# A change to a kernel

A Trainium2 kernel in Tile for eight cores. Each change is traced through the code before it is run; then its result is given, and at the end why.

## The inputs

From the reference program:

~~~python
D_MODEL = 1024
BATCH = 1
SEQ = 1024
DEPTH = 1
CHUNK = 64
A_HEADS = 8
A_EXPAND = 128
A_FDIM = A_HEADS * A_EXPAND
A_IDIM = D_MODEL
A_HEAD_I = A_IDIM // A_HEADS
B_EXPAND = 2
B_INNER = B_EXPAND * D_MODEL
B_HEADDIM = 64
B_HEADS = B_INNER // B_HEADDIM
B_GROUPS = 4
B_HG = B_HEADS // B_GROUPS
B_STATE = 128
B_CONV = 4
B_CONV_DIM = B_INNER + 2 * B_GROUPS * B_STATE
D_FF = -(-8 * D_MODEL // (3 * 256)) * 256
ALPHA = (2.0 * DEPTH) ** 0.25
BETA = (8.0 * DEPTH) ** -0.25
LN_EPS = 1e-5
RMS_EPS = 1e-6
IN_SPLITS = (A_FDIM, A_FDIM, A_IDIM, A_IDIM, B_INNER, B_CONV_DIM, B_HEADS, D_MODEL, D_MODEL)
IN_DIM = sum(IN_SPLITS)
kernel_name = "hybrid_hgrn2_mamba2_deepnorm_adaln"
F32 = jnp.float32
_first_inputs = setup_float32
_narrow_inputs = setup_float32
~~~

The reference program's inputs, by name, type and shape, before any split over the cores:

~~~text
x: bfloat16 [1, 1024, 1024]
c: bfloat16 [1, 1024]
w_ada: bfloat16 [1, 1024, 6144]
b_ada: bfloat16 [1, 6144]
w_in: bfloat16 [1, 1024, 11296]
hgrn_lb: bfloat16 [2, 1024]
hgrn_gnorm: bfloat16 [1, 128]
ssm_conv_w: bfloat16 [1, 4, 3072]
ssm_conv_b: bfloat16 [1, 3072]
ssm_dt_bias: bfloat16 [1, 32]
ssm_a_log: bfloat16 [1, 32]
ssm_d: bfloat16 [1, 32]
ssm_norm: bfloat16 [1, 2048]
w_branch_a: bfloat16 [1, 1024, 1024]
w_branch_b: bfloat16 [1, 2048, 1024]
w_o: bfloat16 [1, 1024, 1024]
ln1_g: bfloat16 [1, 1024]
ln1_b: bfloat16 [1, 1024]
w_ffn_gate: bfloat16 [1, 1024, 2816]
w_ffn_up: bfloat16 [1, 1024, 2816]
w_ffn_down: bfloat16 [1, 2816, 1024]
ln2_g: bfloat16 [1, 1024]
ln2_b: bfloat16 [1, 1024]
~~~

## The kernel

This version passes the check below.

~~~python
import concourse.bass as bass
from concourse import mybir
from concourse.libnrt import ArmIdentity
from concourse.replica_groups import get_dma_mask_from_physical
from concourse.kernels.custom_comms.operand import DstId, remote_transfer
BF = mybir.dt.bfloat16
F32 = mybir.dt.float32
AF = mybir.ActivationFunctionType
OP = mybir.AluOpType
ENG = mybir.EngineType
ALL = [list(range(8))]
by_logical = {a.logical: a.pa for a in (ArmIdentity(k, n=128) for k in range(128))}
ALPHA = 2.0 ** 0.25
KB = 1024
def input_shard_spec():
    return {}
def bc(ap, axis, n):
    a = ap.unsqueeze(axis)
    s = list(a.shape)
    s[axis] = n
    return a.to_broadcast(s)
def kernel(tc, ins, outs):
    with tc.psum_pool(name="ps", bufs=2) as ps, tc.sbuf_pool(name="P", bufs=1) as P, \
            tc.sbuf_pool(name="R", bufs=1) as R, tc.manual_schedule(engines={ENG.Activation, ENG.Pool}):
        body(tc, ins, outs, ps, P, R)
def body(tc, ins, outs, ps, P, R):
    nc = tc.nc
    pid = nc.partition_id()
    V, S, G, T = nc.vector, nc.scalar, nc.gpsimd, nc.tensor
    w_in = ins["w_in"][0].rearrange("(k p) c -> p k c", p=128)
    w_ada = ins["w_ada"][0].rearrange("(k p) c -> p k c", p=128)
    x_in = ins["x"][0]
    grp = pid // 2
    def pj(shape, dt=F32):
        return ps.tile(shape, dt, name="pj", tag="pj", bufs=3)
    def hg(shape, dt=F32):
        return ps.tile(shape, dt, name="hg", tag="hg", bufs=2)
    def ma(shape, dt=F32):
        return ps.tile(shape, dt, name="ma", tag="ma", bufs=3)
    class Region:
        def __init__(self, start):
            self.at = start
        def __call__(self, shape, dt, name, bufs=1):
            n = 4 if dt == F32 else 2
            for d in shape[1:]:
                n *= d
            n = (n + 31) // 32 * 32
            t = [R.tile(shape, dt, name=f"{name}{b}", offset=self.at + b * n) for b in range(bufs)]
            self.at += n * bufs
            return t[0] if bufs == 1 else t
    stream = []
    def load(out, in_, depth=4):
        d = nc.sync.dma_start(out=out, in_=in_)
        if len(stream) >= depth:
            tc.add_manual_dep(d.ins, stream[-depth].ins.name,
                              mybir.DependencyInfo(mybir.DependencyClass.Sync, mybir.DependencyReason.DATA),
                              reason="bounded prefetch")
        stream.append(d)
        return d
    A0, B0, C0 = 0, 60 * KB, 101 * KB + 512
    ra, rb_, rc = Region(A0 + 2 * KB), Region(B0), Region(C0)
    def order(later, earlier):
        tc.add_manual_dep(later.ins, earlier.ins.name,
                          mybir.DependencyInfo(mybir.DependencyClass.NoSync, mybir.DependencyReason.SCHED_ONLY),
                          reason="engine order")
    seq = []
    def D(inst):
        if seq:
            order(inst, seq[-1])
        seq.append(inst)
        return inst
    KALL = 41 * KB + 512
    re_ = Region(C0)
    rt = Region(A0 + 48 * KB)
    grow_d = nc.dram_tensor("grow_d", (32, 128), BF).ap()
    S.preload_act_table_set("silu_and_others")
    cT = P.tile([128, 8], BF, name="cT")
    load(cT[:], ins["c"][0].rearrange("(k p) -> p k", p=128))
    wada = re_([128, 8, 256], BF, "wada")
    xt = [re_([128, 1024], BF, f"xt{i}") for i in range(8)]
    load(xt[0][:], x_in[0:128])
    xo = P.tile([128, 1024], BF, name="xo")
    load(xo[:], x_in[bass.ds(pid * 128, 128), :])
    wadb = R.tile([128, 8, 512], BF, name="wadb", offset=A0 + KALL)
    offa, offb = pid * 256, pid * 512 + 2048
    load(wada[:], w_ada[:, :, bass.ds(offa, 256)])
    bada = P.tile([128, 6], BF, name="bada")
    nc.sync.dma_start(out=bada[:, 0:2], in_=ins["b_ada"][0, bass.ds(offa, 256)].rearrange("(s p) -> p s", p=128))
    nc.sync.dma_start(out=bada[:, 2:6], in_=ins["b_ada"][0, bass.ds(offb, 512)].rearrange("(s p) -> p s", p=128))
    for i in (1, 2):
        load(xt[i][:], x_in[i * 128:(i + 1) * 128], 6)
    identf = P.tile([128, 128], F32, name="identf")
    G.memset(identf[:], 1.0)
    G.affine_select(out=identf[:], in_=identf[:], pattern=[[1, 128]], compare_op=OP.is_equal, fill=0.0, base=0, channel_multiplier=-1)
    ident = P.tile([128, 128], BF, name="ident")
    V.tensor_copy(ident[:], identf[:])
    tri = P.tile([128, 128], BF, name="tri")
    G.memset(tri[:], 1.0)
    G.affine_select(out=tri[:], in_=tri[:], pattern=[[1, 128]], compare_op=OP.is_ge, fill=0.0, base=0, channel_multiplier=-1)
    low = P.tile([128, 128], BF, name="low")
    G.memset(low[:], 1.0)
    G.affine_select(out=low[:], in_=low[:], pattern=[[-1, 128]], compare_op=OP.is_ge, fill=0.0, base=-1, channel_multiplier=1)
    zer = P.tile([128, 128], BF, name="zer")
    V.memset(zer[:], 0.0)
    ones4 = P.tile([128, 4, 128], BF, name="ones")
    V.memset(ones4[:], 1.0)
    ones = ones4[:, 0, :]
    mhalf = P.tile([128, 4], F32, name="mhalf")
    V.memset(mhalf[:], -0.5)
    rmask = R.tile([128, 1024], BF, name="rmask", offset=A0)
    V.memset(rmask[:], 1.0)
    V.memset(rmask[:].rearrange("p (c t) -> p c t", c=8)[:, :, 0:1], 0.0)
    cond = P.tile([128, 8], BF, name="cond")
    S.activation(cond[:], cT[:], AF.Silu)
    last_mm = [None]
    def modulation(w, lo, n, tag, pre=None):
        m = P.tile([128, 8, n + 2 * (pre is not None)], F32, name=f"mod{tag}")
        with tc.collective(replica_groups=ALL, shared_outs=[m[:]], sems=1) as cc:
            own = P.tile([128, m.shape[2]], F32, name=f"mown{tag}")
            if pre:
                pre(own)
            columns(w, lo, n, own)
            inc = cc.remote_dma_broadcast_einops(m[:], own[:], remote_sem=cc.sems[0], repeat="R P F -> S P R F")
            cc.wait_inc(cc.sems[0], inc, acquire=[m[:]])
        return m
    own_done = [None]
    def columns(w, lo, n, own):
        mp = ma([128, n])
        for i in range(n):
            for k in range(8):
                last_mm[0] = T.matmul(mp[:, i:i + 1], w[:, k, i * 128:i * 128 + 128], cond[:, k:k + 1], start=(k == 0), stop=(k == 7))
        own_done[0] = V.tensor_tensor(own[:, 0:n], mp[:], bada[:, lo:lo + n], op=OP.add)
    def keep_warm(n, after):
        p = hg([128, 512])
        for _ in range(n):
            mm = T.matmul(p[:], zer[:], ones4[:].rearrange("p a b -> p (a b)"), start=True, stop=True)
            if after is not None:
                order(mm, after)
        return mm
    def own_stats(own):
        sto = P.tile([128, 2, 6], F32, name="sto")
        for h in range(2):
            D(V.bn_stats(sto[:, h, :], xo[:, h * 512:h * 512 + 512]))
        D(V.bn_aggr(own[:, 2:4], sto[:].rearrange("p a b -> p (a b)")))
        D(V.tensor_scalar_add(own[:, 3:4], own[:, 3:4], 1e-5))
        G.tensor_tensor(own[:, 3:4], own[:, 3:4], mhalf[:, 0:1], op=OP.pow)
    warm = keep_warm(9, None)
    moda = modulation(wada, 0, 2, "a", own_stats)
    keep_warm(6, last_mm[0])
    scp = P.tile([128, 2, 8], F32, name="scp")
    def sh1(k):
        return moda[:, k // 2, k % 2:k % 2 + 1]
    def load_x(i):
        d = load(xt[i][:], x_in[i * 128:(i + 1) * 128], 6)
        tc.add_manual_dep(d.ins, own_done[0].ins.name,
                          mybir.DependencyInfo(mybir.DependencyClass.Sync, mybir.DependencyReason.DATA),
                          reason="exchange first")
    load_x(3)
    load_x(4)
    load_x(5)
    def load_cols(reg, name, off, n):
        t = reg([128, 8, n], BF, name)
        load(t[:], w_in[:, :, bass.ds(off, n)])
        return t
    w_f = load_cols(ra, "w_f", pid * 128 + 1024, 128)
    load_x(6)
    load_x(7)
    w_q = load_cols(ra, "w_q", pid * 128, 128)
    w_id = ra([128, 8, 132], BF, "w_id")
    load(w_id[:, :, 0:128], w_in[:, :, bass.ds(pid * 128 + 2048, 128)])
    load(w_id[:, :, 128:132], w_in[:, :, bass.ds(pid * 4 + 9216, 4)])
    lbr = P.tile([128, 2], BF, name="lbr")
    nc.scalar.dma_start(out=lbr[:], in_=ins["hgrn_lb"][:, bass.ds(pid * 128, 128)].rearrange("r p -> p r"))
    dtb = P.tile([128, 4], BF, name="dtb")
    nc.scalar.dma_start(out=dtb[:], in_=ins["ssm_dt_bias"][0, bass.ds(pid * 4, 4)].partition_broadcast(128))
    alog = P.tile([128, 4], BF, name="alog")
    nc.scalar.dma_start(out=alog[:], in_=ins["ssm_a_log"][0, bass.ds(pid * 4, 4)].partition_broadcast(128))
    bc_off = (pid % 2) * 512 + grp * 128
    w_bc = load_cols(rb_, "w_bc", bc_off + 8192, 128)
    cw = P.tile([128, 3, 4], BF, name="cw")
    cb = P.tile([128, 3], BF, name="cb")
    gn = P.tile([128, 1], BF, name="gn")
    dsk = P.tile([128, 2], BF, name="dsk")
    nw = P.tile([128, 16], BF, name="nw")
    cwv, cbv = ins["ssm_conv_w"][0], ins["ssm_conv_b"][0]
    load(cw[:, 2], cwv[:, bass.ds(bc_off + 2048, 128)].rearrange("k p -> p k"), 6)
    load(cb[:, 2:3], cbv[bass.ds(bc_off + 2048, 128)].rearrange("(p o) -> p o", o=1), 6)
    w_x = load_cols(rb_, "w_x", pid * 256 + 6144, 256)
    load(wadb[:], w_ada[:, :, bass.ds(offb, 512)])
    for j in range(2):
        load(cw[:, j], cwv[:, bass.ds(pid * 256 + j * 128, 128)].rearrange("k p -> p k"), 6)
    load(cb[:, 0:2], cbv[bass.ds(pid * 256, 256)].rearrange("(j p) -> p j", p=128), 6)
    load(gn[:], ins["hgrn_gnorm"][0].rearrange("(p o) -> p o", o=1), 6)
    for j in range(2):
        for hh in range(2):
            load(dsk[hh * 64:hh * 64 + 64, j:j + 1],
                 ins["ssm_d"][0, bass.ds(pid * 4 + 2 * j + hh, 1)].partition_broadcast(64), 6)
    load(nw[:], ins["ssm_norm"][0].rearrange("(k p) -> p k", p=128), 6)
    wo_off = [B0, B0 + 4 * KB]
    w_g = load_cols(rb_, "w_g", pid * 128 + 3072, 128)
    w_z = load_cols(rb_, "w_z", pid * 256 + 4096, 256)
    w_ga = load_cols(rb_, "w_ga", pid * 256 + 9248, 256)
    def finish_stats(st, tag, eps=1e-5):
        mv = P.tile([128, 2], F32, name=f"mv{tag}")
        D(V.bn_aggr(mv[:], st[:].rearrange("p a b -> p (a b)")))
        rs = P.tile([128, 1], F32, name=f"rs{tag}")
        D(V.tensor_scalar_add(rs[:], mv[:, 1:2], eps))
        G.tensor_tensor(rs[:], rs[:], mhalf[:, 0:1], op=OP.pow)
        return mv[:, 0:1], rs
    def half_stats(srcs, tag):
        st = P.tile([128, len(srcs), 6], F32, name=f"bs{tag}")
        for h in range(len(srcs)):
            D(V.bn_stats(st[:, h, :], srcs[h]))
        return st
    uT = [rb_([128, 8, 512], BF, f"uT{h}") for h in range(2)]
    xn = [re_([128, 1024], BF, f"xn{i}") for i in range(8)]
    utp = {}
    tr = [None]
    pre = [(w_f, pj([128, 512])), (w_q, pj([128, 512]))]
    early = [(n, k) for n in range(2) for k in range(8)]
    def utrans(hf, k):
        tp = utp[hf, k] = (ma if k % 2 else hg)([128, 512], BF)
        for i in range(4):
            tr[0] = T.transpose(tp[:, i * 128:(i + 1) * 128], xn[hf * 4 + i][:, k * 128:(k + 1) * 128], ident[:])
    def uevict(hf, k, act):
        utrans(hf, k)
        tp = utp[hf, k]
        if act:
            S.activation(uT[hf][:, k, :], tp[:], AF.Identity, scale=scp[:, 0, k:k + 1], bias=sh1(k))
        else:
            D(V.tensor_scalar(uT[hf][:, k, :], tp[:], scp[:, 0, k:k + 1], sh1(k), op0=OP.mult, op1=OP.add))
    nmr = P.tile([128, 8], F32, name="nmr")
    def xnorm(i, act=False):
        if act:
            S.activation(xn[i][:], xt[i][:], AF.Identity, scale=moda[:, i, 3:4], bias=nmr[:, i:i + 1])
        else:
            D(V.tensor_scalar(xn[i][:], xt[i][:], moda[:, i, 2:3], moda[:, i, 3:4], op0=OP.subtract, op1=OP.mult))
    D(V.scalar_tensor_tensor(nmr[:], moda[:, :, 2], -1.0, moda[:, :, 3], op0=OP.mult, op1=OP.mult))
    xnorm(0)
    xnorm(1, True)
    xnorm(2)
    xnorm(3)
    D(V.tensor_scalar_add(scp[:, 0].rearrange("p (r b) -> p r b", b=2), moda[:, 4:8, 0:2], 1.0))
    G.tensor_scalar(xn[5][:], xt[5][:], moda[:, 5, 2:3], moda[:, 5, 3:4], op0=OP.subtract, op1=OP.mult)
    for k in range(8):
        uevict(0, k, k % 2)
    xnorm(4)
    xnorm(6)
    xnorm(7)
    def ahead(n):
        for _ in range(min(n, len(early))):
            n_, k_ = early.pop(0)
            w, p = pre[n_]
            order(T.matmul(p[:], w[:, k_, :], uT[0][:, k_, :], start=(k_ == 0), stop=(k_ == 7)), tr[0])
    ahead(4)
    for k in range(8):
        uevict(1, k, k % 2)
        ahead(2)
    ahead(16)
    start_done = seq[-1]
    def proj(w, lo, cons, pool=pj, after=None, first=None):
        for hf in range(2):
            if hf == 0 and first is not None:
                cons(hf, first, slice(0, 512))
                continue
            p = pool([128, 512])
            for k in range(8):
                mm = T.matmul(p[:], w[:, k, lo:lo + 128], uT[hf][:, k, :], start=(k == 0), stop=(k == 7))
                if after is not None:
                    order(mm, after)
            cons(hf, p, slice(hf * 512, hf * 512 + 512))
    lm = P.tile([128, 4], F32, name="lm")
    V.tensor_tensor(lm[:, 0:1], lbr[:, 0:1], lbr[:, 1:2], op=OP.max)
    V.tensor_scalar(lm[:, 1:3], lbr[:], lm[:, 0:1], None, op0=OP.subtract)
    th = ra([128, 1024], F32, "th")
    proj(w_f, 0, lambda hf, p, s: S.activation(th[:, s], p[:], AF.Tanh, scale=0.5), first=pre[0][1])
    qs = ra([128, 1024], BF, "qs")
    proj(w_q, 0, lambda hf, p, s: S.activation(qs[:, s], p[:], AF.Silu), first=pre[1][1])
    modb = modulation(wadb, 2, 4, "b")[:].rearrange("p r b -> p (r b)")
    sh2 = modb[:, 8:16]
    V.tensor_scalar_add(scp[:, 1], modb[:, 16:24], 1.0)
    kz = R.tile([128, 8, 8, 128], BF, name="Kall", offset=A0 + KALL)
    G.memset(kz[:].rearrange("p c i s -> p (c i s)").bitcast(F32), 0.0)
    Kall = kz
    S.preload_act_table_set("natural_log_exp_and_others")
    le = P.tile([128, 4], F32, name="le")
    S.activation(le[:, 0:2], lm[:, 1:3], AF.Exp)
    ea = P.tile([128, 4], F32, name="ea")
    S.activation(ea[:], alog[:], AF.Exp)
    V.tensor_tensor(le[:, 2:3], le[:, 0:1], le[:, 1:2], op=OP.add)
    V.reciprocal(le[:, 3:4], le[:, 2:3])
    lb = P.tile([128, 1], F32, name="lb")
    V.tensor_tensor(lb[:], le[:, 0:1], le[:, 3:4], op=OP.mult)
    oml = P.tile([128, 1], F32, name="oml")
    V.tensor_tensor(oml[:], le[:, 1:2], le[:, 3:4], op=OP.mult)
    homl = P.tile([128, 1], F32, name="homl")
    V.tensor_scalar_mul(homl[:], oml[:], 0.5)
    V.tensor_scalar(th[:], th[:], 1.0, homl[:], op0=OP.add, op1=OP.mult)
    t32 = ra([128, 1024], F32, "t32", 2)
    gl = t32[0]
    S.activation(gl[:], th[:], AF.Ln, bias=lb[:])
    kk = ra([128, 1024], BF, "kk")
    kk_done = V.tensor_scalar(kk[:], th[:], -1.0, oml[:], op0=OP.mult, op1=OP.add)
    bcum = ra([128, 1024], F32, "bcum")
    V.tensor_tensor_scan(bcum[:], rmask[:], gl[:], 0.0, op0=OP.mult, op1=OP.add)
    vv = rc([128, 8, 128], BF, "vv")
    dtr = P.tile([128, 8, 4], F32, name="dtr")
    for c0 in (0, 3, 6):
        n = min(3, 8 - c0)
        p = pj([128, 3, 132])
        for c in range(c0, c0 + n):
            for k in range(8):
                T.matmul(p[:, c - c0, :], uT[c // 4][:, k, (c % 4) * 128:(c % 4) * 128 + 128], w_id[:, k, :], start=(k == 0), stop=(k == 7))
        V.tensor_tensor(dtr[:, c0:c0 + n, :], p[:, 0:n, 128:132], bc(dtb[:], 1, n), op=OP.add)
        V.tensor_scalar_mul(vv[:, c0:c0 + n, :], p[:, 0:n, 0:128], 128.0 ** -0.5)
    dtf = dtr[:].rearrange("p c h -> p (c h)")
    ab = P.tile([128, 32], F32, name="ab")
    V.scalar_tensor_tensor(ab[:], dtf, -1.0, dtf, op0=OP.mult, op1=OP.min)
    S.activation(ab[:], ab[:], AF.Exp)
    S.activation(ab[:], ab[:], AF.Ln, bias=1.0)
    delta = P.tile([128, 8, 4], F32, name="delta")
    V.scalar_tensor_tensor(delta[:].rearrange("p c h -> p (c h)"), dtf, 0.0, ab[:], op0=OP.max, op1=OP.add)
    nea = P.tile([128, 4], F32, name="nea")
    V.tensor_scalar_mul(nea[:], ea[:], -1.0)
    ab16 = P.tile([128, 8, 4], BF, name="ab16")
    V.tensor_tensor(ab16[:], delta[:], bc(nea[:], 1, 8), op=OP.mult)
    abf = ab16[:].rearrange("p c h -> p (c h)")
    pd = ma([128, 64])
    T.matmul(pd[:, 0:32], low[:], abf, start=True, stop=True)
    T.matmul(pd[:, 32:64], ones, abf, start=True, stop=True)
    dd = P.tile([128, 64], F32, name="dd")
    decs, dl = dd[:, 0:32], dd[:, 32:64]
    dlast = [None]
    TA = rc([128, 4, 128], BF, "TA", 3)
    EE = rc([128, 8, 4, 128], BF, "EE")
    EA = rc([128, 8, 4, 128], BF, "EA")
    def decay_steps(c):
        G.tensor_tensor(TA[c % 3][:], bc(tri[:], 1, 4), bc(ab16[:, c, :], 2, 128), op=OP.mult)
    def decay(c):
        if c >= 3:
            decay_steps(c)
        tf = TA[c % 3][:].rearrange("p h t -> p (h t)")
        p = ma([128, 512])
        dlast[0] = T.matmul(p[:], low[:], tf, start=True, stop=True)
        S.activation(EE[:, c].rearrange("p h t -> p (h t)"), p[:], AF.Exp)
        if c:
            p = ma([128, 512])
            dlast[0] = T.matmul(p[:], ones, tf, start=True, stop=True)
            S.activation(EA[:, c].rearrange("p h t -> p (h t)"), p[:], AF.Exp)
    wo_off += [rb_.at, rb_.at + 4 * KB]
    xr = [rb_([128, 1028], BF, f"xr{j}") for j in range(3)]
    cwf = P.tile([128, 3, 4], F32, name="cwf")
    cbf = P.tile([128, 3], F32, name="cbf")
    dw = rb_([128, 3, 4, 128], BF, "dw")
    def conv(j, hf):
        p = pj([128, 512])
        for t in range(4):
            T.matmul(p[:], dw[:, j, t, :], xr[j][:, hf * 512 + t + 1:hf * 512 + t + 513], start=(t == 0), stop=(t == 3))
        return p
    def raw(j, w, lo):
        V.memset(xr[j][:, 0:4], 0.0)
        proj(w, lo, lambda hf, p, s: V.tensor_copy(xr[j][:, 4 + hf * 512:4 + hf * 512 + 512], p[:]))
    order(V.tensor_copy(cwf[:, 2], cw[:, 2]), kk_done)
    order(V.tensor_copy(cbf[:, 2:3], cb[:, 2:3]), kk_done)
    for t in range(4):
        V.tensor_scalar_mul(dw[:, 2, t, :], ident[:], cwf[:, 2, t:t + 1])
    raw(2, w_bc, 0)
    bco = rc([128, 1024], BF, "bco")
    for hf in range(2):
        S.activation(bco[:, hf * 512:hf * 512 + 512], conv(2, hf)[:], AF.Identity, bias=cbf[:, 2:3])
    over = Region(rc.at)
    bcall = R.tile([128, 8, 1024], BF, name="bcall", offset=rc.at)
    rc.at += 16 * KB
    b3 = bcum[:].rearrange("p (a s) -> p a s", s=16)
    b4 = bcum[:].rearrange("p (c t) -> p c t", c=8)
    refs = ra([128, 64], F32, "refs")
    V.tensor_copy(refs[:], b3[:, :, 7])
    d1 = t32[1]
    V.tensor_tensor(d1[:].rearrange("p (a s) -> p a s", s=16), b3, bc(refs[:], 2, 16), op=OP.subtract)
    t16 = ra([128, 1024], BF, "t16", 3)
    eq, ek, eb = t16
    S.activation(dd[:], pd[:], AF.Exp)
    S.activation(ek[:], d1[:], AF.Exp, scale=-1.0)
    Kd = ra([128, 8, 8, 16], BF, "Kd")
    V.tensor_tensor(Kd[:].rearrange("p c i s -> p (c i s)"), ek[:], kk[:], op=OP.mult)
    Edf = ra([128, 8, 8, 8], F32, "Edf")
    r3 = refs[:].rearrange("p (c i) -> p c i", c=8)
    for c in range(2):
        decay_steps(c)
    G.tensor_tensor(Edf[:], bc(r3, 3, 8), bc(r3, 2, 8), op=OP.subtract)
    G.tensor_scalar_min(Edf[:], Edf[:], 0.0)
    decay_steps(2)
    with tc.collective(replica_groups=ALL, shared_outs=[bcall[:]], sems=1) as cc:
        inc = cc.remote_dma_broadcast_einops(bcall[:], bco[:], remote_sem=cc.sems[0], repeat="R P F -> S P R F")
        cc.wait_inc(cc.sems[0], inc, acquire=[bcall[:]])
    Ee = ra([128, 8, 8, 8], BF, "Ee")
    S.activation(eq[:], d1[:], AF.Exp)
    def raw_half(j, lo, hf):
        p = pj([128, 512])
        for k in range(8):
            order(T.matmul(p[:], w_x[:, k, lo:lo + 128], uT[hf][:, k, :], start=(k == 0), stop=(k == 7)), dlast[0])
        V.tensor_copy(xr[j][:, 4 + hf * 512:4 + hf * 512 + 512], p[:])
    for j in range(2):
        V.memset(xr[j][:, 0:4], 0.0)
    decay(0)
    raw_half(0, 0, 0)
    S.activation(Ee[:], Edf[:], AF.Exp)
    decay(1)
    raw_half(0, 0, 1)
    dec = P.tile([128, 8], F32, name="dec")
    S.activation(dec[:], b4[:, :, 127], AF.Exp)
    Q = ra([128, 1024], BF, "Q")
    assert ra.at <= A0 + KALL, ra.at
    ra.at = A0 + KALL + 16 * KB
    V.tensor_tensor(Q[:], eq[:], qs[:], op=OP.mult)
    d2 = t32[0]
    V.tensor_tensor(d2[:].rearrange("p (c t) -> p c t", c=8), bc(b4[:, :, 127], 2, 128), b4, op=OP.subtract)
    el = t16[1]
    S.activation(el[:], d2[:], AF.Exp)
    S.activation(eb[:], bcum[:], AF.Exp)
    for i in range(8):
        V.tensor_tensor(Kall[:, :, i, 0:16 * (i + 1)].rearrange("p c (j s) -> p c j s", s=16),
                        Kd[:, :, 0:i + 1, :], bc(Ee[:, :, i, 0:i + 1], 3, 16), op=OP.mult)
    Kh = ra([128, 1024], BF, "Kh")
    V.tensor_tensor(Kh[:], el[:], kk[:], op=OP.mult)
    Qh = rc([128, 1024], BF, "Qh")
    V.tensor_tensor(Qh[:], eb[:], qs[:], op=OP.mult)
    for c in range(2, 8):
        decay(c)
        if c < 4:
            raw_half(1, 128, c - 2)
        if c == 4:
            before_scores = dlast[0]
    A = rc([128, 8, 128], BF, "A")
    for hf in range(2):
        p = hg([128, 4, 128])
        for c in range(4):
            for i in range(8):
                t0 = (hf * 4 + c) * 128 + i * 16
                mm = T.matmul(p[:, c, i * 16:i * 16 + 16], Kall[:, hf * 4 + c, i, :], Q[:, t0:t0 + 16], start=True, stop=True)
                if c == i == 0:
                    order(mm, before_scores)
        V.tensor_tensor(A[:, hf * 4:hf * 4 + 4, :], p[:], bc(tri[:], 1, 4), op=OP.mult)
    KhT = rc([128, 8, 128], BF, "KhT")
    for hf in range(2):
        p = hg([128, 4, 128], BF)
        for c in range(4):
            T.transpose(p[:, c, :], Kh[:, (hf * 4 + c) * 128:(hf * 4 + c + 1) * 128], ident[:])
        V.tensor_copy(KhT[:, hf * 4:hf * 4 + 4, :], p[:])
    St = rc([128, 128], F32, "St", 2)
    Sb = rc([128, 8, 128], BF, "Sb")
    for c in range(7):
        p = hg([128, 128])
        T.matmul(p[:], KhT[:, c, :], vv[:, c, :], start=True, stop=True)
        if c == 0:
            V.tensor_copy(St[1][:], p[:])
        else:
            V.scalar_tensor_tensor(St[(c + 1) % 2][:], St[c % 2][:], dec[:, c:c + 1], p[:], op0=OP.mult, op1=OP.add)
        V.tensor_copy(Sb[:, c + 1, :], St[(c + 1) % 2][:])
    gp = ma([32, 128])
    T.matmul(gp[:], modb, identf[:], start=True, stop=True)
    g16 = P.tile([32, 128], BF, name="g16")
    V.tensor_scalar_mul(g16[:], gp[:], 1.0 / ALPHA)
    growb = P.tile([128, 2, 1024], BF, name="growb")
    nc.sync.dma_start(out=grow_d[:, :], in_=g16[:])
    for s in range(2):
        nc.sync.dma_start(out=growb[:, s, :], in_=grow_d[s * 24:s * 24 + 8, :].flatten().partition_broadcast(128))
    order(V.tensor_copy(cwf[:, 0:2], cw[:, 0:2]), kk_done)
    order(V.tensor_copy(cbf[:, 0:2], cb[:, 0:2]), kk_done)
    for j in range(2):
        for t in range(4):
            V.tensor_scalar_mul(dw[:, j, t, :], ident[:], cwf[:, j, t:t + 1])
    S.preload_act_table_set("silu_and_others")
    xs = [rc([128, 1024], BF, f"xs{j}") for j in range(4)]
    for j in range(2):
        S.activation(xs[2 + j][:], bcall[:, bass.ds(grp * 2 + j, 1), :].rearrange("p a t -> p (a t)"), AF.Silu)
    for j in range(2):
        for hf in range(2):
            S.activation(xs[j][:, hf * 512:hf * 512 + 512], conv(j, hf)[:], AF.Silu, bias=cbf[:, j:j + 1])
    BT, CT = xs[2], xs[3]
    def rowscale(sums, mul, tag, p, n=4, after=None):
        r = P.tile([128, n], F32, name=f"rsc{tag}")
        V.tensor_scalar(r[:], sums, mul, 1e-6, op0=OP.mult, op1=OP.add)
        rb = P.tile([128, n], BF, name=f"rsb{tag}")
        G.tensor_tensor(rb[:], r[:], mhalf[:, 0:n], op=OP.pow)
        for c in range(n):
            mm = T.matmul(p[:, c, :], rb[:, c:c + 1].to_broadcast([128, 128]), ident[:], start=True, stop=True)
            if after is not None:
                order(mm, after)
        return mm if after is not None else p
    def a2a(cc, sem, dst, src):
        d, s_ = dst[:].rearrange("p s a t -> p s (a t)"), src[:].rearrange("p s a t -> p s (a t)")
        inc = cc.remote_dma_broadcast_einops(d, s_, remote_sem=sem, rearrange="R P S F -> S P R F")
        return lambda: cc.wait_inc(sem, inc, acquire=[d])
    Bt = rc([128, 8, 128], BF, "Bt")
    cbm = rc([128, 8, 128], BF, "cbm")
    for hf in range(2):
        p = ma([128, 4, 128], BF)
        p2 = ma([128, 4, 128])
        for c4 in range(4):
            sl = slice((hf * 4 + c4) * 128, (hf * 4 + c4 + 1) * 128)
            T.transpose(p[:, c4, :], BT[:, sl], ident[:])
            T.matmul(p2[:, c4, :], BT[:, sl], CT[:, sl], start=True, stop=True)
        V.tensor_copy(Bt[:, hf * 4:hf * 4 + 4, :], p[:])
        V.tensor_tensor(cbm[:, hf * 4:hf * 4 + 4, :], p2[:], bc(tri[:], 1, 4), op=OP.mult)
    xdt = over([128, 8, 4, 64], BF, "xdt")
    xst = over([128, 8, 4, 64], BF, "xst")
    for c in range(8):
        p = ma([128, 256], BF)
        for j in range(2):
            T.transpose(p[:, j * 128:(j + 1) * 128], xs[j][:, c * 128:(c + 1) * 128], ident[:])
        V.tensor_tensor(xdt[:, c], p[:].rearrange("p (h q) -> p h q", h=4), bc(delta[:, c, :], 2, 64), op=OP.mult)
        G.tensor_tensor(xst[:, c], xdt[:, c], bc(decs[:, c * 4:c * 4 + 4], 2, 64), op=OP.mult)
    sb = over([128, 8, 256], BF, "sb")
    st = rt([128, 256], F32, "st", 4)
    stt = rc([128, 256], F32, "stt", 2)
    def chain(c):
        p = ma([128, 256])
        T.matmul(p[:], Bt[:, c, :], xst[:, c].rearrange("p h q -> p (h q)"), start=True, stop=True)
        cur = st[(c + 1) % 4]
        if c == 0:
            V.tensor_copy(cur[:], p[:])
        else:
            tmp, prev = stt[c % 2], st[c % 4]
            V.tensor_tensor(tmp[:].rearrange("p (h q) -> p h q", h=4), prev[:].rearrange("p (h q) -> p h q", h=4), bc(dl[:, c * 4:c * 4 + 4], 2, 64), op=OP.mult)
            V.tensor_tensor(cur[:], tmp[:], p[:], op=OP.add)
        G.tensor_copy(sb[:, c + 1, :], cur[:])
    for c in range(4):
        chain(c)
    sg = rc([128, 1024], BF, "sg")
    proj(w_g, 0, lambda hf, p, s: S.activation(sg[:, s], p[:], AF.Silu))
    sendA = rc([128, 8, 1, 128], BF, "sendA")
    gnf = P.tile([128, 1], F32, name="gnf")
    order(V.tensor_copy(gnf[:], gn[:]), kk_done)
    sq = rt([128, 512], BF, "sq", 2)
    yg = rt([128, 512], BF, "yg", 2)
    for hf in range(2):
        p = hg([128, 4, 128])
        for c4 in range(4):
            c = hf * 4 + c4
            T.matmul(p[:, c4, :], vv[:, c, :], A[:, c, :], start=True, stop=(c == 0))
            if c:
                T.matmul(p[:, c4, :], Sb[:, c, :], Qh[:, c * 128:(c + 1) * 128], start=False, stop=True)
        pf = p[:].rearrange("p c t -> p (c t)")
        S.activation(sq[hf][:], pf, AF.Square)
        p2 = ma([128, 4])
        for c in range(4):
            T.matmul(p2[:, c:c + 1], sq[hf][:, c * 128:c * 128 + 128], ones4[:, 0, 0:1], start=True, stop=True)
        p3 = rowscale(p2[:], 1.0 / 128, f"h{hf}", ma([128, 4, 128]))
        V.scalar_tensor_tensor(yg[hf][:], pf, gnf[:], sg[:, hf * 512:hf * 512 + 512], op0=OP.mult, op1=OP.mult)
        V.tensor_tensor(sendA[:, hf * 4:hf * 4 + 4, 0, :], yg[hf][:].rearrange("p (c t) -> p c t", c=4), p3[:], op=OP.mult)
    recvA = P.tile([128, 8, 1, 128], BF, name="recvA")
    recvG = P.tile([128, 8, 2, 128], BF, name="recvG")
    recv2 = P.tile([128, 8, 2, 128], BF, name="recv2")
    with tc.collective(replica_groups=ALL, shared_outs=[t[:].rearrange("p s a t -> p s (a t)") for t in (recvA, recv2, recvG)], sems=3) as cc:
        got_a = a2a(cc, cc.sems[0], recvA, sendA)
        for c in range(4, 7):
            chain(c)
        zs = [rc([128, 1024], BF, f"zs{j}") for j in range(2)]
        for j in range(2):
            proj(w_z, j * 128, lambda hf, p, s: S.activation(zs[j][:, s], p[:], AF.Silu))
        for c in range(8):
            V.tensor_tensor(EE[:, c], EE[:, c], bc(cbm[:, c, :], 1, 4), op=OP.mult)
            if c:
                V.tensor_tensor(EA[:, c], EA[:, c], bc(CT[:, c * 128:(c + 1) * 128], 1, 4), op=OP.mult)
        yB = over([128, 8, 2, 128], BF, "yB")
        yt = rc([128, 512], BF, "yt", 2)
        dskf = P.tile([128, 2], F32, name="dskf")
        order(V.tensor_copy(dskf[:], dsk[:]), kk_done)
        for hf in range(2):
            yp = [pj([128, 512]) for _ in range(2)]
            for c4 in range(4):
                c = hf * 4 + c4
                for h in range(4):
                    o = yp[h // 2][(h % 2) * 64:(h % 2) * 64 + 64, c4 * 128:(c4 + 1) * 128]
                    ylmm = T.matmul(o, xdt[:, c, h, :], EE[:, c, h, :], start=True, stop=(c == 0))
                    if c:
                        ylmm = T.matmul(o, sb[:, c, h * 64:(h + 1) * 64], EA[:, c, h, :], start=False, stop=True)
            for j in range(2):
                V.scalar_tensor_tensor(yt[j][:], xs[j][:, hf * 512:hf * 512 + 512], dskf[:, j:j + 1], yp[j][:], op0=OP.mult, op1=OP.add)
                ylast = V.tensor_tensor(yB[:, hf * 4:hf * 4 + 4, j, :], yt[j][:].rearrange("p (c t) -> p c t", c=4),
                                zs[j][:, hf * 512:hf * 512 + 512].rearrange("p (c t) -> p c t", c=4), op=OP.mult)
        got_2 = a2a(cc, cc.sems[1], recv2, yB)
        sendG = rc([128, 8, 2, 128], BF, "sendG")
        gt = rt([128, 512], F32, "gt", 2)
        for j in range(2):
            def fin(hf, p, s):
                g = gt[hf]
                S.activation(g[:], p[:], AF.Tanh, scale=0.5)
                V.tensor_scalar(sendG[:, hf * 4:hf * 4 + 4, j, :], g[:].rearrange("p (c t) -> p c t", c=4), 0.5, 0.5, op0=OP.mult, op1=OP.add)
            proj(w_ga, j * 128, fin, hg, ylmm if j else None)
        got_g = a2a(cc, cc.sems[2], recvG, sendG)
        got_a()
        got_2()
        la, lbg, lc = Region(A0), Region(B0), Region(C0)
        wa_s = ins["w_branch_a"][0].rearrange("(k p) c -> p k c", p=128)
        wb_s = ins["w_branch_b"][0].rearrange("(k p) c -> p k c", p=128)
        wo_s = ins["w_o"][0].rearrange("(k p) c -> p k c", p=128)
        wa = [la([128, 2, 1024], BF, f"wa{k}") for k in range(4)]
        wb = [la([128, 2, 1024], BF, f"wb{k}") for k in range(8)]
        seq.clear()
        wo = [R.tile([128, 2, 1024], BF, name=f"wo{k}", offset=wo_off[k]) for k in range(4)]
        spare = [B0 + 8 * KB + 4 * KB * i for i in range(6)]
        assert wo_off[2] >= spare[5] + 4 * KB and wo_off[3] + 4 * KB <= C0, (wo_off, spare)
        for k in range(4):
            load(wa[k][:], wa_s[:, 2 * k:2 * k + 2], 3)
        for k in range(8):
            load(wb[k][:], wb_s[:, 2 * k:2 * k + 2], 3)
        for k in range(4):
            load(wo[k][:], wo_s[:, 2 * k:2 * k + 2], 3)
        rows = {}
        for n in ["ln1_g", "ln1_b", "ln2_g", "ln2_b"]:
            rows[n] = lc([128, 1024], BF, n)
            load(rows[n][:], ins[n][0].partition_broadcast(128))
        sqb = lc([128, 16, 128], BF, "sqb")
        yn = lc([128, 16, 128], BF, "yn")
        yw = lc([128, 16, 128], BF, "yw")
        mT = lc([128, 8, 128], BF, "mT")
        mab = lc([128, 4, 128], F32, "mab", 2)
        r1 = lc([128, 1024], F32, "r1")
        x1 = lc([128, 1024], F32, "x1")
        xh = lc([128, 1024], BF, "xh")
        u2 = lc([128, 8, 128], BF, "u2")
        sg2 = lc([128, 2, 128], BF, "sg2", 2)
        hT = lc([128, 2, 128], BF, "hT", 2)
        of = lc([128, 1024], BF, "of")
        axh = lc([128, 1024], BF, "axh")
        NB = 11
        TOP = lc.at
        wg_s = ins["w_ffn_gate"][0].rearrange("(k p) c -> p k c", p=128)
        wu_s = ins["w_ffn_up"][0].rearrange("(k p) c -> p k c", p=128)
        wd_s = ins["w_ffn_down"][0].rearrange("(k p) c -> p k c", p=128)
        slots = []
        slots += spare
        slots += [A0 + 48 * KB + 4 * KB * i for i in range(3)]
        while lc.at + 4 * KB <= 186 * KB:
            slots.append(lc.at)
            lc.at += 4 * KB
        slots += [A0 + 4 * KB * i for i in range(12)] + wo_off
        blocks = []
        for b in range(NB):
            t = []
            for i, (nm, sh, src) in enumerate((("wg", [128, 8, 256], wg_s[:, :, b * 256:(b + 1) * 256]),
                                               ("wu", [128, 8, 256], wu_s[:, :, b * 256:(b + 1) * 256]),
                                               ("wd", [128, 2, 1024], wd_s[:, 2 * b:2 * b + 2, :]))):
                w = R.tile(sh, BF, name=f"{nm}{b}", offset=slots[3 * b + i])
                load(w[:], src, 3)
                t.append(w)
            blocks.append(t)
        yb16 = recv2[:].rearrange("p r a t -> p (r a) t")
        nwf = P.tile([128, 16], F32, name="nwf")
        order(V.tensor_copy(nwf[:], nw[:]), kk_done)
        for j in range(16):
            S.activation(yw[:, j, :], yb16[:, j, :], AF.Identity, scale=nwf[:, j:j + 1])
        ps_sum = [ma([128, 1]), ma([128, 1]), hg([128, 1]), hg([128, 1])]
        for g in range(4):
            gs = slice(4 * g, 4 * g + 4)
            V.tensor_tensor(sqb[:, gs], yb16[:, gs], yb16[:, gs], op=OP.mult)
            for j in range(4):
                mm = T.matmul(ps_sum[g][:], sqb[:, g * 4 + j, :], ones4[:, 0, 0:1], start=(j == 0), stop=(j == 3))
                if g == j == 0:
                    first_sum = mm
        sums = mm
        sums0 = first_sum
        pas = [pj([128, 4, 128]) for _ in range(2)]
        def branch_a(i, after):
            for k in range(8):
                mm = T.matmul(pas[i // 4][:, i % 4, :], wa[k // 2][:, k % 2, i * 128:i * 128 + 128], recvA[:, k, 0, :], start=(k == 0), stop=(k == 7))
                if after is not None:
                    order(mm, after)
            if i % 4 == 3:
                S.activation(mab[i // 4][:], pas[i // 4][:], AF.Identity)
            return mm
        for i in range(7):
            mm = branch_a(i, sums if i > 4 else None)
            if i == 4:
                order(sums0, mm)
        ps_row = [ma([128, 1, 128]), ma([128, 1, 128]), hg([128, 1, 128]), hg([128, 1, 128])]
        pbs = [pj([128, 4, 128]) for _ in range(2)]
        for q in range(2):
            T.matmul(pbs[q][:].rearrange("p a b -> p (a b)"), zer[:], ones4[:].rearrange("p a b -> p (a b)"), start=True, stop=False)
        def branch(groups, m, after=None):
            mc = m * 128
            for k in (4 * g + i for g in groups for i in range(4)):
                mm = T.matmul(pbs[m // 4][:, m % 4, :], wb[k // 2][:, k % 2, mc:mc + 128], yn[:, k, :], start=False, stop=(k == 15 and m % 4 == 3))
                if after is not None:
                    order(mm, after)
            return mm
        def normed(g, after):
            row = rowscale(ps_sum[g][:], 1.0 / 512, f"b{g}", ps_row[g], 1, after)
            gs = slice(4 * g, 4 * g + 4)
            return row, V.tensor_tensor(yn[:, gs], yw[:, gs], ps_row[g][:].to_broadcast([128, 4, 128]), op=OP.mult)
        row0, _ = normed(0, mm)
        branch_a(7, row0)
        row = None
        for g in range(2):
            for m in range(8):
                mm = branch((g,), m, row if m == 4 else None)
                if m == 3:
                    row, ynlast = normed(g + 1, mm)
                    if g:
                        row, ynlast = normed(3, row)
        for k in range(4):
            order(V.tensor_tensor(wo[k][:], wo[k][:], bc(growb[:, 0, :], 1, 2), op=OP.mult), ylast if k < 2 else ynlast)
        got_g()
        for q in range(2):
            mq = mab[q][:].rearrange("p (r a) t -> p r a t", a=2)
            order(V.tensor_tensor(mq, mq, recvG[:, q * 2:q * 2 + 2, :, :], op=OP.mult), ynlast)
        for q in range(2):
            for m in range(4):
                branch((2, 3), q * 4 + m)
            pb = pbs[q]
            mb = r1[:, q * 512:q * 512 + 512].rearrange("p (m t) -> p m t", m=4)
            mul = V.tensor_tensor(mb.rearrange("p (r a) t -> p r a t", a=2), pb[:].rearrange("p (r a) t -> p r a t", a=2), recvG[:, 4 + q * 2:6 + q * 2, :, :], op=OP.mult)
            if q:
                order(mul, madd)
            madd = V.tensor_tensor(mT[:, q * 4:q * 4 + 4, :], mab[q][:], mb, op=OP.add)
    def ln_rows(acc, gr, br, out, tmp, pieces):
        mu, rs = finish_stats(half_stats([p[:] for p, _, _ in acc], out.name), out.name, 1e-5 / ALPHA ** 2)
        def first(a, n):
            src = next(p[:, a - b:a - b + n] for p, b, w in acc if b <= a < b + w)
            D(V.scalar_tensor_tensor(tmp[:, a:a + n], src, mu, gr[:, a:a + n], op0=OP.subtract, op1=OP.mult))
        def second(a, n):
            D(V.scalar_tensor_tensor(out[:, a:a + n], tmp[:, a:a + n], rs[:], br[:, a:a + n], op0=OP.mult, op1=OP.add))
        for f, a, n in pieces(first, second):
            f(a, n)
    hps = [(pj([128, 512]), 0, 512), (pj([128, 256]), 512, 256), (ma([128, 256]), 768, 256)]
    for p, a, n in hps:
        T.matmul(p[:], ident[:], xo[:, a:a + n], start=True, stop=False)
    for k0 in (0, 4):
        for p, a, n in hps:
            for k in range(k0, k0 + 4):
                wlast = T.matmul(p[:], mT[:, k, :], wo[k // 2][:, k % 2, a:a + n], start=False, stop=(k == 7))
    keep_warm(22, wlast)
    stc = P.tile([128, 2, 6], F32, name="stc")
    ln_rows(hps, rows["ln1_g"], rows["ln1_b"], x1, r1, lambda f, g: ((f, 0, 512), (f, 512, 256), (f, 768, 256), (g, 0, 512), (g, 512, 512)))
    for q in range(2):
        D(V.bn_stats(stc[:, q, :], x1[:, q * 512:q * 512 + 512]))
    mu, rs = finish_stats(stc, "c")
    for q in range(4):
        sl = slice(q * 256, q * 256 + 256)
        D(V.tensor_scalar(xh[:, sl], x1[:, sl], mu, rs[:], op0=OP.subtract, op1=OP.mult))
    tps = [hg([128, 4, 128], BF), ma([128, 4, 128], BF)]
    for k in range(8):
        T.transpose(tps[k // 4][:, k % 4, :], xh[:, k * 128:(k + 1) * 128], ident[:])
    for k in range(8):
        if k < 3:
            S.activation(u2[:, k, :], tps[0][:, k, :], AF.Identity, scale=scp[:, 1, k:k + 1], bias=sh2[:, k:k + 1])
        else:
            D(V.tensor_scalar(u2[:, k, :], tps[k // 4][:, k % 4, :], scp[:, 1, k:k + 1], sh2[:, k:k + 1], op0=OP.mult, op1=OP.add))
    yps = [(pj([128, n]), a, n) for a, n in ((0, 512), (512, 256), (768, 256))]
    ffprev = V.tensor_copy(axh[:], x1[:])
    D(ffprev)
    for b in range(NB):
        wg, wu, wd = blocks[b]
        pg = hg([128, 2, 128])
        pu = ma([128, 2, 128])
        last = b == NB - 1
        for m, (w, p) in (((m, wp) for m in range(2) for wp in ((wg, pg), (wu, pu))) if last else
                          ((m, wp) for wp in ((wg, pg), (wu, pu)) for m in range(2))):
            for k in range(8):
                mm = T.matmul(p[:, m, :], w[:, k, m * 128:m * 128 + 128], u2[:, k, :], start=(k == 0), stop=(k == 7))
        for ms in ((slice(0, 1), slice(1, 2)) if last else (slice(0, 2),)):
            S.activation(sg2[b % 2][:, ms], pg[:, ms], AF.Silu)
            hlast = V.tensor_tensor(hT[b % 2][:, ms], sg2[b % 2][:, ms], pu[:, ms], op=OP.mult)
        if b == NB - 2:
            held = (hT[b % 2], wd)
        wds = V.tensor_tensor(wd[:], wd[:], bc(growb[:, 1, :], 1, 2), op=OP.mult)
        order(wds, ffprev)
        ffprev = hlast
        if b == 1:
            for p, a, n in yps:
                T.matmul(p[:], ident[:], axh[:, a:a + n], start=False, stop=False)
        if b == NB - 2:
            continue
        todo = [(hT[b % 2], wd, b, m, y) for m in range(2) for y in yps]
        if last:
            todo = [(*held, NB - 2, m, y) for m in range(2) for y in yps] + todo
        for h, w, bb, m, (p, a, n) in todo:
            i = T.matmul(p[:], h[:, m, :], w[:, m, a:a + n], start=(bb == 0 and m == 0), stop=(bb == NB - 1 and m == 1))
            if last:
                order(i, mm)
                mm = i
    PIECES = tuple((256 * i, 256) for i in range(4))
    oreg = Region(B0 + 8 * KB)
    oall = [oreg([128, 8, n], BF, f"oall{a}") for a, n in PIECES]
    for o in oall:
        G.memset(o[:].rearrange("p r d -> p (r d)").bitcast(F32), 0.0)
    ov = outs[0][0].rearrange("(r p) d -> p r d", p=128)
    with tc.collective(replica_groups=ALL, shared_outs=[o[:] for o in oall], sems=4) as cc:
        seq.clear()
        ln_rows(yps, rows["ln2_g"], rows["ln2_b"], of, r1, lambda f, g: [(h, a, n) for h, i in ((f, 0), (f, 1), (g, 0), (g, 1), (f, 2), (g, 2), (f, 3), (g, 3)) for a, n in PIECES[i:i + 1]])
        for arm in tc.SwitchCoreId([ENG.Pool], n=128):
            rank = arm.logical % 8
            base = arm.logical - rank
            if rank:
                pa = by_logical[base]
                mask = get_dma_mask_from_physical(arm.pa.phys, pa.phys)
                for i, (a, n) in enumerate(PIECES):
                    cc.remote_dma_fused([remote_transfer(
                        dst_ids=[DstId(rid=pa.rid, pnc=pa.pnc)], dma_engine_mask=mask, remote_sem=cc.sems[i].sem,
                        src=of[:, a:a + n], dst=oall[i][:, rank, :])])
            else:
                cc.wait_entry_barrier(synchronizes=[])
                n = sum(bin(get_dma_mask_from_physical(by_logical[base + r].phys, arm.pa.phys)).count("1") for r in range(1, 8))
                for i in range(4):
                    cc.wait_inc(cc.sems[i], n, acquire=[oall[i][:]])
    def store(i):
        a, n = PIECES[i]
        nc.sync.dma_start(out=ov[:, 1:8, a:a + n], in_=oall[i][:, 1:8, :])
    nc.sync.dma_start(out=ov[:, 0, 0:512], in_=of[:, 0:512])
    store(0)
    nc.sync.dma_start(out=ov[:, 0, 512:1024], in_=of[:, 512:1024])
    for i in range(1, 4):
        store(i)
~~~

## The check

Each version is built for the chip and then run in the instruction-level simulator with its race detector on. The run must end, and the outputs must be finite and agree with the reference within bounds. A version can fail by a data race, a semaphore race, a deadlock, NaN or inf, wrong values, a read of memory that it has not written, or a refusal by the build. The simulator fills memory that was never written with NaN and refuses most reads of bytes that still belong to an earlier tile. Tile gives a tile its slot at its first write; tiles of one tag take their slots in the order in which the code first writes them, while other ready work may be reordered; a deadlock over slots is found when the kernel is built. The race detector takes semaphore waits and drains, with what follows from them, as order. Queue order serves between TensorE's matmuls and transposes, except in the row-tile case below; on another engine it does not order a compute instruction's write after an earlier compute instruction's read, whatever the distance. It also counts as data races, when nothing orders them, two engines on one PSUM bank and 32-partition quadrant, reads included; two matmuls from different row tiles of one tiling mode into one bank and quadrant; and two Pool instructions in which different Q7 cores both read or both write the same 16 partitions, the cores being counted from each operand's start partition. A wait on an engine's compute instruction covers its earlier compute instructions. Most reads of SBUF or PSUM bytes last written under another tensor's name are refused, padding included.

## Change 1, to the kernel above

~~~diff
--- before.py
+++ after.py
@@ -63,6 +63,7 @@
         tc.add_manual_dep(later.ins, earlier.ins.name,
                           mybir.DependencyInfo(mybir.DependencyClass.NoSync, mybir.DependencyReason.SCHED_ONLY),
                           reason="engine order")
+        return later
     seq = []
     def D(inst):
         if seq:
@@ -157,14 +158,13 @@
                           reason="exchange first")
     load_x(3)
     load_x(4)
-    load_x(5)
     def load_cols(reg, name, off, n):
         t = reg([128, 8, n], BF, name)
         load(t[:], w_in[:, :, bass.ds(off, n)])
         return t
     w_f = load_cols(ra, "w_f", pid * 128 + 1024, 128)
-    load_x(6)
-    load_x(7)
+    for i in (5, 6, 7):
+        load_x(i)
     w_q = load_cols(ra, "w_q", pid * 128, 128)
     w_id = ra([128, 8, 132], BF, "w_id")
     load(w_id[:, :, 0:128], w_in[:, :, bass.ds(pid * 128 + 2048, 128)])
@@ -218,17 +218,26 @@
     tr = [None]
     pre = [(w_f, pj([128, 512])), (w_q, pj([128, 512]))]
     early = [(n, k) for n in range(2) for k in range(8)]
-    def utrans(hf, k):
-        tp = utp[hf, k] = (ma if k % 2 else hg)([128, 512], BF)
-        for i in range(4):
-            tr[0] = T.transpose(tp[:, i * 128:(i + 1) * 128], xn[hf * 4 + i][:, k * 128:(k + 1) * 128], ident[:])
+    def utrans(hf, k, parts=range(4)):
+        if (hf, k) not in utp:
+            utp[hf, k] = (ma if k % 2 else hg)([128, 512], BF)
+        for i in parts:
+            tr[0] = chain_mm(T.transpose(utp[hf, k][:, i * 128:(i + 1) * 128], xn[hf * 4 + i][:, k * 128:(k + 1) * 128], ident[:]))
+    def chain_mm(mm):
+        if tr[0] is not None:
+            order(mm, tr[0])
+        return mm
     def uevict(hf, k, act):
-        utrans(hf, k)
         tp = utp[hf, k]
         if act:
             S.activation(uT[hf][:, k, :], tp[:], AF.Identity, scale=scp[:, 0, k:k + 1], bias=sh1(k))
         else:
             D(V.tensor_scalar(uT[hf][:, k, :], tp[:], scp[:, 0, k:k + 1], sh1(k), op0=OP.mult, op1=OP.add))
+    def ahead(n):
+        for _ in range(min(n, len(early))):
+            n_, k_ = early.pop(0)
+            w, p = pre[n_]
+            tr[0] = chain_mm(T.matmul(p[:], w[:, k_, :], uT[0][:, k_, :], start=(k_ == 0), stop=(k_ == 7)))
     nmr = P.tile([128, 8], F32, name="nmr")
     def xnorm(i, act=False):
         if act:
@@ -241,21 +250,25 @@
     xnorm(2)
     xnorm(3)
     D(V.tensor_scalar_add(scp[:, 0].rearrange("p (r b) -> p r b", b=2), moda[:, 4:8, 0:2], 1.0))
-    G.tensor_scalar(xn[5][:], xt[5][:], moda[:, 5, 2:3], moda[:, 5, 3:4], op0=OP.subtract, op1=OP.mult)
     for k in range(8):
-        uevict(0, k, k % 2)
+        utrans(0, k)
+        uevict(0, k, k in (1, 3, 5))
+        if k == 7:
+            ahead(3)
     xnorm(4)
+    xnorm(5)
     xnorm(6)
     xnorm(7)
-    def ahead(n):
-        for _ in range(min(n, len(early))):
-            n_, k_ = early.pop(0)
-            w, p = pre[n_]
-            order(T.matmul(p[:], w[:, k_, :], uT[0][:, k_, :], start=(k_ == 0), stop=(k_ == 7)), tr[0])
-    ahead(4)
-    for k in range(8):
-        uevict(1, k, k % 2)
+    ahead(5)
+    for k in range(5):
+        utrans(1, k, range(3))
+    for k in range(5):
+        utrans(1, k, (3,))
+        uevict(1, k, k in (1, 3))
+    for k in range(5, 8):
         ahead(2)
+        utrans(1, k)
+        uevict(1, k, k in (5, 7))
     ahead(16)
     start_done = seq[-1]
     def proj(w, lo, cons, pool=pj, after=None, first=None):
~~~

### Trace

1. The hunks, in the diff's order.
 - `order` now ends in `return later`; no buffer is touched.
 - `load_x(5)` moves behind the load of `w_f`, next to `load_x(6)` and `load_x(7)`. Touched: `xt[5]`, `w_f` and positions in `stream`.
 - `utrans` gains `parts` and reuses a tile found in `utp`. Each transpose is chained through `chain_mm` to `tr[0]`. Touched: PSUM tags `hg` (bufs=2) and `ma` (bufs=3).
 - `uevict` no longer calls `utrans`. `ahead` moves up, and its matmuls join the same chain. Touched: two `pj` tiles in `pre`.
 - `xn[5]` moves from Pool to Vector as `xnorm(5)`.
 - The first-half loop calls `utrans` and then `uevict`; Activation takes k = 1, 3, 5; `ahead(3)` runs at k = 7.
 - The second half opens five tiles with parts 0 to 2, then writes part 3 and evicts each of them, then handles k = 5 to 7.

2. Does `return later` alter a caller? `D` calls `order(inst, seq[-1])` and ignores the result, as do the other uses. In `chain_mm` the result is also ignored and `mm` is returned. Closed.

3. The loads. `load(out, in_, depth)` makes a load wait on `stream[-depth]`, always an earlier entry. With `w_f` ahead of `load_x(5)`, waits still point backwards only. `load_x` also waits on `own_done[0]`, set inside `modulation(wada, ...)`, which is traced before `load_x(3)`. `w_f` itself needs no `own_done`. The tile `xt[5]` is written by its DMA before `xnorm(5)` reads it, and Tile tracks that. No cycle arises here.

4. Operands of `xnorm(5)`: `V.tensor_scalar(xn[5], xt[5], moda[:,5,2:3], moda[:,5,3:4], subtract, mult)`. All are in SBUF on 128 partitions, and both pointer scalars are F32, so they share a dtype as the Trainium skill's scalar-operand page asks. This is the same form as `xnorm(4)`. Legal.

5. First half, by hand.
 - k=0: hg slot a gets four transposes, chained; Vector evicts.
 - k=1: ma; Activation evicts.
 - k=2: hg slot b; Vector evicts.
 - k=3: ma; Activation evicts.
 - k=4: hg slot a again. The tile of k=0 must be released, which needs `uevict(0,0)`. Of the PSUM tiles that reads only tile (0,0), whose four transposes come earlier in the chain. It can proceed.
 - k=6: slot b, after `uevict(0,2)`, likewise. k=7: the fourth ma tile, after `uevict(0,1)`.
 
 The `keep_warm` hg tiles have no reader beyond their own matmuls, so they release too. At k=7 `ahead(3)` multiplies `uT[0][:, 0..2, :]`, written by the evictions of k = 0, 1, 2. Of the transposes, those depend only on earlier ones. The first half closes.

6. Chain direction. `tr[0] = chain_mm(...)`: the new instruction is ordered after the old `tr[0]`, and then replaces it. Hence every transpose and every `ahead` matmul is totally ordered in traced order on TensorE. TensorE is not in `manual_schedule(engines={ENG.Activation, ENG.Pool})`, so its other ready work may move, but these explicit edges hold for this list.

7. `ahead(5)` before the second half takes (0,3) to (0,7), reading `uT[0]` columns 3 to 7. Evictions (0,3) to (0,7) depend on transposes already behind in the chain. `pre[0]` ends its group with `k_ == 7`. Closed.

8. Second half, first loop: `for k in range(5): utrans(1, k, range(3))`. The tile choice is `(ma if k % 2 else hg)([128, 512], BF)`.
 - k=0: hg tile H0, transposes of `xn[4]`, `xn[5]`, `xn[6]` into columns 0 to 383.
 - k=1: ma tile M1.
 - k=2: hg tile H2.
 - k=3: ma tile M3.
 - k=4: hg tile H4.
 
 That makes three hg tiles and two ma tiles. A [128,512] BF tile is 1 KiB per partition, padded to one bank, so tag `hg` with bufs=2 holds two of them. Question: can H4 get a slot at its first write?

9. H4 needs H0 or H2 released. The slots of the first-half tiles (0,4) and (0,6) go to H0 and H2 after their evictions, so no third one remains. A release depends on all accessors of the tile. For H0 these are parts 0 to 2, part 3 from `utrans(1, 0, (3,))`, and the Vector read in `uevict(1, 0, ...)`, which reads all 512 columns. For H2 they include `utrans(1, 2, (3,))` and `uevict(1, 2, ...)`.

10. Can part 3 of H0 run before H4's first transpose? `utrans(1, 0, (3,))` finds `(1,0)` in `utp`, so it writes the same H0. Its transpose passes through `chain_mm`, and `tr[0]` at that point is the last part (i=2) of H4. The edge is therefore: H0 part 3 after H4 part 2, after H4 part 0. H4 part 0 waits for the release of H0, which waits for H0 part 3. That is a cycle. H2 part 3 comes later still in the chain, so it cannot free the other slot.

11. Could another party break it? The `ma` tag is a separate set of slots, and M1 and M3 fit in its three. The edges are `NoSync` with `SCHED_ONLY`, still an order the scheduler must keep between instructions of one engine. Even if H4's write could be delayed, part 3 of H0 has to come after it. The cycle does not depend on timing or on the choice of ready work.

12. Remaining places, briefly. k = 5 to 7 would use ma, hg, ma, with evictions right after the transposes, so each is alone sound. `ahead(2)` there has (1,0) onward left to do: 3 + 5 matmuls were taken of 16, then 2 in each of three trips, and `ahead(16)` empties the rest. The first-half `proj` uses `pre` only after that. Splitting one bank between parts 0 to 2 and part 3 is harmless for the bits: the transposes do not accumulate, and each element pair is an aligned word.

13. Weighing. The only fault found is the slot cycle on `hg`: three tiles opened before any is closed, two slots, and a chain that puts the closing transpose of the first tile behind the opening of the third. It is certain on every schedule. A deadlock over slots is found when the kernel is built, so it precedes any run-time fault. The forecast is a deadlock at the first write of the third `hg` tile, k = 4 of the second half.

Verdict before the run: it deadlocks (chance of passing: 3 in 100).

### Result

The version deadlocked.

~~~text
concourse.bass_interp.DeadlockException: Deadlock detected!
Tile hg_345 (needed by I-346, InstMatmult from kernel.py::225) is waiting for a slot of tag 'hg' (without tag= or offset=, a tile's tag is its name) of pool 'ps' (bufs=2); all of that tag's slots are held by hg_329, hg_337.
Tile wa00_1292 (needed by I-1308, InstDMACopy from kernel.py::53) is waiting for a slot of tag 'offset=0 bytes=4096 bufs=1 align_bytes=32' of pool 'R' (bufs=1); live tiles on the bytes of that tag's free slots: rmask_151, w_f0_207.
Tile wa10_1293 (needed by I-1309, InstDMACopy from kernel.py::53) is waiting for a slot of tag 'offset=4096 bytes=4096 bufs=1 align_bytes=32' of pool 'R' (bufs=1); live tiles on the bytes of that tag's free slots: w_id0_214, w_q0_212.
If the tiles on a line above must be live at the same time, raise bufs= for their tag or give some of them another tag.
If tiles on the same bytes must be live at the same time, give one of them other bytes, for example with offset= or a larger ring window.
Core 0, ins I-347, InstMatmult from kernel.py::225 deadlocked waiting for instruction I-346, InstMatmult from kernel.py::225 to start in instruction I-347
Core 0, ins I-348, InstMatmult from kernel.py::225 deadlocked waiting for instruction I-347, InstMatmult from kernel.py::225 to start in instruction I-348
Core 0, ins I-350, InstTensorScalarPtr from kernel.py::235 deadlocked waiting for instruction I-349, InstMatmult from kernel.py::225 to complete in instruction I-350
Core 0, ins I-352, InstActivation from kernel.py::233 deadlocked waiting for instruction I-351, InstMatmult from kernel.py::225 to complete in instruction I-352
Core 0, ins I-354, InstTensorScalarPtr from kernel.py::235 deadlocked waiting for instruction I-353, InstMatmult from kernel.py::225 to complete in instruction I-354
Core 0, ins I-354, InstTensorScalarPtr from kernel.py::235 deadlocked waiting for instruction I-350, InstTensorScalarPtr from /
~~~

## Trying a fix

Steps 9 and 10 found this cycle: hg_329 and hg_337 are the tiles of k=0 and k=2, hg_345 that of k=4, first written by I-346; closing transpose I-349 is chained behind it. Swapping the tags in the second half fits five open tiles: three ma, two hg.

~~~diff
--- before.py
+++ after.py
@@ -221,5 +221,5 @@
     def utrans(hf, k, parts=range(4)):
         if (hf, k) not in utp:
-            utp[hf, k] = (ma if k % 2 else hg)([128, 512], BF)
+            utp[hf, k] = (ma if (k + hf) % 2 else hg)([128, 512], BF)
         for i in parts:
             tr[0] = chain_mm(T.transpose(utp[hf, k][:, i * 128:(i + 1) * 128], xn[hf * 4 + i][:, k * 128:(k + 1) * 128], ident[:]))
~~~

With hf=1, k = 0, 2, 4 take ma (bufs=3) and k = 1, 3 take hg (bufs=2), so every opening write needs only first-half evictions. Then k=5 reuses hg of k=1, k=6 ma of k=0 and k=7 hg of k=3, each evicted from transposes earlier in the chain. No bank is added. The risk is a later fault that the build's deadlock hid, in the moved loads or the xn[5] move; both were traced clean. Chance of passing: 88 in 100.

The patched version passed the check.

The patched version passed, which confirms that the slot cycle is gone and that no second fault lay behind it in the check; it was not run on a chip. The patch cures the fault, adds no explicit order edge and gives up no part of the change. "Needs only first-half evictions" is true of slots alone: the opening transposes also read `xn[4]` to `xn[6]`. No hunk was tested alone, and a sixth open tile would find no slot.

## Why change 1 failed

The deciding rule is the slot count in the code: a slot frees only after all accessors of its tile, so the code may open no more unfinished tiles of a tag than its `bufs`, unless the last accesses of an open tile may come before the next opening. Before the change, `uevict` called `utrans` itself, so all four transposes and the eviction of a tile stood in the code ahead of the next tile's first write.

On a chip. The build stops while the instructions are being ordered, so no program exists and nothing reaches a chip.

The trace in hindsight. Steps 8 to 10 decided it, and they hold against the message, which names two holders and one waiter on `hg`. Step 9 rests on the release rule, which the held slots bear out. Step 11 takes the `NoSync` edge as a kept order, and the listed waits of one transpose on the start of the one before fit that. Those waits lie within `hg_345`; the deciding one, of I-349 on I-348, is not among the lines printed and follows from `chain_mm`.

The count of step 12 holds too: 3 + 5 matmuls, three trips of 2, and 2 left for `ahead(16)`. The patched version passed with the moved loads, the Vector `xnorm(5)` and the split transposes all in place, as steps 3, 4 and 12 expected of them.

To carry over. When a loop is split so that several tiles of one tag are opened before the first is finished, count the open tiles per tag against `bufs`, and check whether an explicit order edge, or an engine's fixed order, puts one of the last accesses behind the opening of a tile that needs its slot.
